# A change to a kernel

A Trainium2 kernel in raw Bass. Each change is traced through the code before it is run; then its result is given, and at the end why.

## The inputs

From the reference program:

~~~python
D_MODEL = 1024
BATCH = 1
SEQ = 2048
DEPTH = 1
HEAD_DIM = 64
A_HEADS = 8
B_HEADS = 8
B_KV_HEADS = 2
IDX_HEADS = 4
IDX_DIM = 64
TOPK_MAX = 256
WINDOW = 128
BLOCK = 128
N_BUCKETS = 32
MAX_DISTANCE = 128
D_FF = 3072
CONV_W = 3
LN_EPS = 1e-5
ALPHA = (2 * DEPTH) ** 0.25
BETA = (8 * DEPTH) ** -0.25
A_Q = A_HEADS * HEAD_DIM
A_KV = HEAD_DIM
IDX_Q = IDX_HEADS * IDX_DIM
IDX_K = IDX_DIM
IDX_W = IDX_HEADS
B_Q = B_HEADS * HEAD_DIM
B_KV = B_KV_HEADS * HEAD_DIM
GATE = 2 * D_MODEL
IN_SIZES = (A_Q, A_KV, A_KV, IDX_Q, IDX_K, IDX_W, B_Q, B_KV, B_KV, GATE)
IN_VALUE_SLOTS = (2, 8)
D_IN = sum(IN_SIZES)
SPLIT_POINTS = tuple(int(c) for c in np.cumsum(IN_SIZES)[:-1])
kernel_name = "hybrid_dsa_swa_sink_gated_deepnorm"
_drawn_inputs = setup_inputs
def setup_inputs(seed: int = 0) -> dict:
    key = jax.random.key(seed)
    ks = jax.random.split(key, 16)
    f32 = jnp.float32
    nrm = lambda k, shape, s: jax.random.normal(k, shape, f32) * s
    col_scale = jnp.concatenate([
        jnp.full((n,), BETA if idx in IN_VALUE_SLOTS else 1.0, f32)
        for idx, n in enumerate(IN_SIZES)])
    return {
        "x": nrm(ks[0], (BATCH, SEQ, D_MODEL), 1.0),
        "w_in": nrm(ks[1], (DEPTH, D_MODEL, D_IN), D_MODEL ** -0.5) * col_scale,
        "w_pa": nrm(ks[2], (DEPTH, A_Q, D_MODEL), A_Q ** -0.5 * BETA),
        "w_pb": nrm(ks[3], (DEPTH, B_Q, D_MODEL), B_Q ** -0.5 * BETA),
        "w_o": nrm(ks[4], (DEPTH, D_MODEL, D_MODEL), D_MODEL ** -0.5 * BETA),
        "attn_sinks": nrm(ks[5], (DEPTH, B_HEADS), 0.5),
        "rel_bias": nrm(ks[6], (N_BUCKETS, A_HEADS + B_HEADS), 0.5),
        "ln1_g": 1.0 + nrm(ks[7], (DEPTH, D_MODEL), 0.02),
        "ln1_b": nrm(ks[8], (DEPTH, D_MODEL), 0.02),
        "w_up": nrm(ks[9], (DEPTH, D_MODEL, 2 * D_FF), D_MODEL ** -0.5 * BETA),
        "conv_w": nrm(ks[10], (DEPTH, CONV_W, 2 * D_FF), CONV_W ** -0.5),
        "conv_b": nrm(ks[11], (DEPTH, 2 * D_FF), 0.02),
        "w_down": nrm(ks[12], (DEPTH, D_FF, D_MODEL), D_FF ** -0.5 * BETA),
        "ln2_g": 1.0 + nrm(ks[13], (DEPTH, D_MODEL), 0.02),
        "ln2_b": nrm(ks[14], (DEPTH, D_MODEL), 0.02),
    }
def setup_inputs(seed=0):
    import zlib
    import numpy as np
    out = dict(_drawn_inputs(seed))
    spreads = {}
    factors = {'w_pa': 4.281,
     'w_pb': 3.557,
     'w_o': 2.741,
     'attn_sinks': 29.528,
     'rel_bias': 7.048,
     'ln1_g': 7.754,
     'ln1_b': 8.184,
     'conv_b': 8.0,
     'ln2_g': 7.512,
     'ln2_b': 7.876}
    for name, (base, spread) in spreads.items():
        noise = np.random.default_rng([zlib.crc32(name.encode()), seed]).standard_normal(out[name].shape)
        drawn = base * np.exp(spread * noise) if base else spread * noise
        out[name] = __import__('jax').numpy.asarray(drawn.astype(out[name].dtype))
    for name, factor in factors.items():
        out[name] = (out[name] * factor).astype(out[name].dtype)
    return out
~~~

## The kernel

This version passes the check below. Parts that the changes do not touch are left out, as marked.

~~~python
from contextlib import ExitStack
import concourse.bass as bass
from concourse import mybir
ALU = mybir.AluOpType
ACT = mybir.ActivationFunctionType
AX = mybir.AxisListType
F32 = mybir.dt.float32
F32R = mybir.dt.float32r
BF16 = mybir.dt.bfloat16
I32 = mybir.dt.int32
P = 128
SEQ, DM, DH = 2048, 1024, 64
NB = SEQ // P
KT = DM // P
HEADS = 8
QW = HEADS * P
# ... lines 17 to 23 left out
C_QA, C_KA, C_QI, C_KI, C_WI, C_QB, C_KB, C_VB, C_G = 0, 512, 640, 896, 960, 964, 1476, 1604, 1732
D_IN = C_G + 2 * DM
NEG = -1.0e30
LOW = -3.0e38
CH = 512
NCH = SEQ // CH
# ... lines 30 to 41 left out
    def sb(self, name, shape, dt):
        return self.ctx.enter_context(self.nc.sbuf_tensor(f"{self.name}_{name}", shape, dt))
    def ps(self, name, shape, dt=F32):
# ... lines 45 to 56 left out
def stage_front(nc, xt, w_idx, w_main, rel, onehot, zt, mask, bands, ident, sca, khh, near, nearq, kva):
    with Stage(nc, "frt") as s:
# ... lines 59 to 79 left out
        wi = s.sb("wi", [P, NB, IDX_HEADS], F32)
# ... lines 81 to 89 left out
        row = first("row", [16, 2, BAND], F32)
# ... lines 91 to 106 left out
        S = {n: s.sem(n) for n in names}
# ... lines 108 to 111 left out
        work = [(n, c, min(CH, (n + 1) * P - c * CH)) for n in range(FIRST, NB) for c in range(-(-(n + 1) * P // CH))]
        upto = [sum(1 for n, c, w in work if n < 4 * (k + 1)) for k in range(NCH)]
# ... lines 114 to 186 left out
        def _(sp):
# ... lines 188 to 200 left out
            def store(j):
# ... lines 202 to 204 left out
                sp.dma_start(zt[r0:r0 + P, c0:c0 + CH], out[:, j % RO, :]).then_inc(S[f"st{j % RO}"], 16)
            def fetch():
# ... lines 207 to 210 left out
                sp.dma_start(kva[:], zt[C_KA:C_KA + P, :]).then_inc(S["pre"], 16)
                sp.wait_ge(S["sta"], 16 * HALF)
                sp.wait_ge(S["bst"], 32)
                for kind in range(2):
                    src = bass.AP(tensor=bands.tensor, offset=(16 + 8 * kind) * P * BAND + P - 1,
                                  ap=[[BAND - 1, P], [P * BAND, HEADS], [1, 2 * P]])
                    sp.dma_start(nearq[:, kind], src).then_inc(S["pre"], 16)
                    for step in range(2):
                        src = bass.AP(tensor=bands.tensor, offset=(8 * kind) * P * BAND + P - 1 + P * step,
                                      ap=[[BAND - 1, P], [P * BAND, HEADS], [1, P]])
                        sp.dma_start(near[:, kind, step, :].rearrange("p (h q) -> p h q", h=HEADS), src).then_inc(S["pre"], 16)
# ... lines 222 to 237 left out
            for m in range(2):
                sp.dma_start(bands[m], row[:, m, :].rearrange("h (o d) -> h o d", o=1)
                             .broadcast_to([16, P, BAND])).then_inc(S["bst"], 16)
# ... lines 241 to 335 left out
        def _(dve):
            n_dv = 0
            def link(ins):
                nonlocal n_dv
                n_dv += 1
                ins.then_inc(S["dv"], 1)
                return n_dv
# ... lines 343 to 372 left out
            def begin():
                dve.wait_ge(S["dg"], M)
                dve.wait_ge(S["limd"], NA + 1 + TURNS)
                for i in range(M):
# ... lines 377 to 379 left out
                    link(dve.tensor_scalar((gt, eq)[i % 2][:, 0:w], scores(i), 0.0, 0.0, ALU.is_ge, ALU.add, accum_out=cnt[:, i:i + 1]))
                dve.wait_ge(S["dv"], n_dv)
                dve.wait_ge(S["dv"], link(dve.tensor_scalar(neg[:], cnt[:], TOPK - 0.5, None, ALU.is_lt)))
                link(dve.tensor_scalar(step[:], neg[:], -2.0, 1.0, ALU.mult, ALU.add))
                dve.wait_ge(S["dv"], link(dve.tensor_scalar(neg1[:], neg[:], 1.0, None, ALU.mult)))
                link(dve.tensor_scalar(thr[:], neg1[:], 31, None, ALU.logical_shift_left))
                link(dve.tensor_copy(side[:, 0:ND], step[:, 0:ND]))
                link(dve.tensor_scalar(side[:, ND:M], step[:, ND:M], -1.0, None, ALU.mult))
                dve.wait_ge(S["dv"], n_dv)
                assert n_dv == dv_base
            def turn(t):
                v = link(dve.tensor_tensor(cand[:], thr[:], bits[:, t:t + 1].broadcast_to([P, M]), ALU.bitwise_or))
                assert v == dv_cand + PER * t
                dve.wait_ge(S["dv"], v)
                for i in range(ND):
# ... lines 395 to 397 left out
                    link(dve.tensor_scalar((gt, eq)[i % 2][:, 0:w], scores(i), cand[:, i:i + 1].bitcast(F32), 0.0,
# ... lines 399 to 401 left out
                dve.wait_ge(S["dv"], link(dve.tensor_tensor(dif[:], cnt[:], lim[:], ALU.subtract)))
                dve.wait_ge(S["dv"], link(dve.tensor_tensor(dif[:], dif[:], side[:], ALU.mult)))
                dve.wait_ge(S["dv"], link(dve.tensor_scalar(okm[:], dif[:], 0.0, -1.0, ALU.is_lt, ALU.add)))
                dve.wait_ge(S["dv"], link(dve.scalar_tensor_tensor(thr[:], okm[:], bits[:, t:t + 1], thr[:], ALU.bitwise_and, ALU.bitwise_or)))
            def adjust():
                assert n_dv == dv_turns
                dve.wait_ge(S["adj"], 1)
                for i in range(ND, M):
# ... lines 410 to 412 left out
                    link(dve.tensor_scalar((gt, eq)[i % 2][:, 0:w], scores(i), thr[:, i:i + 1].bitcast(F32), 0.0,
                                           ALU.is_gt, ALU.add, accum_out=cnt[:, i:i + 1]))
                dve.wait_ge(S["dv"], n_dv)
                v = link(dve.scalar_tensor_tensor(up1[:, ND:M], cnt[:, ND:M], TOPK - 0.5, step[:, ND:M], ALU.is_ge, ALU.mult))
                assert v == dv_above
                dve.wait_ge(S["adj"], 2)
            def keep(i):
                w = (blocks[i] + 1) * P
                src, t = scores(i), thr[:, i:i + 1].bitcast(F32)
                link(dve.tensor_scalar(eq[:, 0:w], src, t, None, ALU.is_equal))
                dve.wait_ge(S["dv"], link(dve.tensor_scalar(gt[:, 0:w], src, t, 0.0, ALU.is_gt, ALU.add, accum_out=cnt[:, i:i + 1])))
                link(dve.tensor_scalar(need[:, i:i + 1], cnt[:, i:i + 1], -1.0, float(TOPK), ALU.mult, ALU.add))
                dve.wait_ge(S["dv"], link(dve.tensor_tensor_scan(rank[:, 0:w], eq[:, 0:w], eq[:, 0:w], 0.0, ALU.add, ALU.max)))
                dve.wait_ge(S["dv"], link(dve.scalar_tensor_tensor(sel[:, 0:w], rank[:, 0:w], need[:, i:i + 1], eq[:, 0:w], ALU.is_le, ALU.mult)))
                dve.wait_ge(S["dv"], link(dve.tensor_tensor(sel[:, 0:w], sel[:, 0:w], gt[:, 0:w], ALU.add)))
# ... lines 428 to 450 left out
                    accumulate(j)
                    if j == len(work) - 1:
                        begin()
                elif op == "turn":
                    turn(j)
                elif op == "adjust":
                    adjust()
                elif op == "keep":
                    keep(j)
        @block.tensor
        def _(pe):
            def column(c, t, k):
                f0, w = t * P, min(P, WI - t * P)
                if t == 0 and k % 4 == 0:
                    pe.wait_ge(S["xld"], 2 * c + k // 4 + 1)
                    pe.wait_ge(S["iwl"], k // 4 + 1)
                if k == 0 and c:
                    pe.wait_ge(S["iq"], 3 * (c - 1) + t + 1)
                ins = split3(pe, acc[0:w, t, :], ih[:, k, f0:f0 + w], il[:, k, f0:f0 + w], xh[:, c % 2, k, :], xl[:, c % 2, k, :],
                             k == 0, k == KT - 1)
                if k == KT - 1:
                    ins.then_inc(S["cm"], 1)
            def score(g):
                n, c, w = work[g]
                q, n0 = n // 4, n % 4 * P
                pe.wait_ge(S["iq"], 3 * (q + 1))
                if g == 0:
                    pe.wait_ge(S["tev"], 1)
                for h in range(IDX_HEADS):
                    if g:
                        pe.wait_ge(S["rd"], IDX_HEADS * (g - 1) + h + 1)
                    pe.matmul(dots[:, h, 0:w], qst[:, q % 2, h, n0:n0 + P], khh[:, c * CH:c * CH + w], start=True, stop=False)
                    pe.matmul(dots[:, h, 0:w], qst[:, q % 2, h, n0:n0 + P], klo[:, c * CH:c * CH + w],
                              start=False, stop=True).then_inc(S["dm"], 1)
            def main(j, k):
                l, a = items[j]
                r = l % RW
                if k == 0:
                    pe.wait_ge(S["wld"], l + 1)
                    if x_load[j] < 4:
                        pe.wait_ge(S["xld"], 2 * (x_load[j] + 1))
                    else:
                        pe.wait_ge(S["xlp"], 2 * (x_load[j] - 3))
                    if j < 3:
                        pe.wait_ge(S["iq"], 3 * (NCH - 1) + j + 1)
                    elif j == 3:
                        pe.wait_ge(S["wiv"], NCH)
                    else:
                        pe.wait_ge(S["ev"], j - 3)
                ins = split3(pe, acc[:, j % 4, :], wh[:, r, k, :], wl[:, r, k, :], xh[:, a % 2, k, :], xl[:, a % 2, k, :],
                             k == 0, k == KT - 1)
                if k == KT - 1:
                    ins.then_inc(S["mm"], 1)
            for op, j, k in plan:
                if op == "col":
                    column(j, k // KT, k % KT)
                elif op == "tab":
                    pe.wait_ge(S["tl"], 48)
                    for m in range(2):
                        ins = pe.matmul(dots[0:16, m, 0:BAND], val[0:65, :], oh[0:65, m, :], start=True, stop=True)
                    ins.then_inc(S["tab"], 1)
                elif op == "wt":
                    pe.wait_ge(S["iev"], 3 * (j + 1))
                    if j:
                        pe.wait_ge(S["wiv"], j)
                    for n in range(4):
                        ins = pe.transpose(acc[:, 3, n * IDX_HEADS:(n + 1) * IDX_HEADS], wt[:, n * P:(n + 1) * P],
                                           ident[0:IDX_HEADS, 0:IDX_HEADS])
                    ins.then_inc(S["tr"], 1)
                elif op == "score":
                    score(j)
                elif op == "main":
                    main(j, k)
# ... lines 524 to 530 stand in the diff
        index = {b: i for i, b in enumerate(seq)}
        pairs = [2 if kind else n + 1 for kind, n in seq]
        first = [sum(pairs[:b]) for b in range(len(seq) + 1)]
        steps = [(b, i) for b in range(len(seq)) for i in range(pairs[b])]
        kr = s.sb("raw", [P, 2, QW], F32)
        qst = s.sb("qst", [P, NQ, QW], F32R)
        q2 = s.sb("q2", [P, NQ, QW], F32R)
        khh = s.sb("khh", [P, SEQ], F32R)
        klo = s.sb("klo", [P, SEQ], F32R)
        vhi = s.sb("vhi", [P, NB, P], F32R)
        vlo = s.sb("vlo", [P, NB, P], F32R)
        kbr = s.sb("kbr", [P, 2, 2, 2, P], F32)
        vbr = s.sb("vbr", [P, 2, 2, P], F32)
        khb, klb, vhb, vlb = (s.sb(n, [P, 6, 2, P], F32R) for n in ("khb", "klb", "vhb", "vlb"))
        bhi = s.sb("bhi", [P, 2, 2, QW], F32R)
        blo = s.sb("blo", [P, 2, 2, QW], F32R)
        bq = s.sb("bq", [P, 2, HEADS, 2 * P], BF16)
        msk = s.sb("msk", [P, 3, SEQ], BF16)
        cm = s.sb("cm", [P, 2 * P], BF16)
        cms = s.sb("cms", [P, P], BF16)
        idb = s.sb("idb", [P, P], BF16)
        idr = s.sb("idr", [P, P], F32R)
        nid = s.sb("nid", [P, P], F32)
# ... lines 554 to 561 stand in the diff
        ov = s.ps("ov", [P, QW])
        banks = stp[:].rearrange("p a b -> p (a b)")
        names = ("lsn", "rnd", "kr", "kdone", "tp", "tpe", "vdone", "bhd", "bld", "c0", "c1", "c2", "cst",
                 "lq0", "lq1", "lm0", "lm1", "lm2", "lb0", "lb1", "qr", "qd", "kh", "kd", "vt", "vh", "vd", "sqd", "sqr", "dvl",
                 "dgd", "nm", "q2d", "std", "ex", "ph", "pl", "pv", "eva", "evd", "rc", "yd", "st0", "st1")
        S = {n: s.sem(n) for n in names}
        block = s.block()
        def tops_of(b):
            kind, n = seq[b]
            if kind:
                return [(h, 0) for h in range(0, HEADS, 2)]
            return [(h, c) for h in range(HEADS) for c in range(-(-(n + 1) * P // CH))]
        plan, later, pend = [], [], []
        for b, (kind, n) in enumerate(seq):
            pend.append([("q", b, 0)] + ([("kv", b, 0), ("vt", b, 0)] if kind else [])
                        + [("top", b, x) for x in tops_of(b)] + [("max", b, 0), ("spread", b, 0), ("spread", b, 1)])
        tick, nl, nv = 0, 0, 0
        asked, peaked, spread_at = {}, {}, {}
        def is_ready(op, b):
            n = seq[b][1]
            if op == "q":
                return b == len(asked) and (not asked or tick > asked[b - 1])
            if op == "kv":
                return n < 2 or nv >= first[index[1, n - 2] + 1]
            if op == "max":
# ... lines 587 to 592 stand in the diff
            cur = steps[nl][0] if nl < len(steps) else len(seq)
            for b in range(min(len(seq), cur + NQ)):
                while pend[b] and left > 0.3 and is_ready(pend[b][0][0], b):
                    op, _, x = pend[b].pop(0)
                    if op == "q" or op == "kv":
                        asked[b] = tick
                        plan.append((op, b, x))
                        continue
                    room.append((op, b, x))
                    if op == "max":
                        peaked[b] = tick
                    elif op == "spread":
                        spread_at[b] = tick
                        left -= 0.5
                    elif op == "vt":
                        left = 0.0
                    else:
                        left -= 0.2 + (0.5 if seq[b][0] else min(CH, (seq[b][1] + 1) * P - x[1] * CH) / 1024.0)
            can = nl < len(steps) and not pend[steps[nl][0]] and spread_at[steps[nl][0]] + 1 < tick
            if can:
                plan.append(("logits", *steps[nl]))
                nl += 1
            plan += room[:1]
            if nv < (nl - LAG if can else nl):
                b, i = steps[nv]
                plan.append(("values", b, (i, 0)))
                plan += room[1:2]
                plan.append(("values", b, (i, 1)))
                plan += room[2:]
                nv += 1
                if i == pairs[b] - 1:
                    plan.append(("finish", b, 0))
                    later += [("invert", b, a) for a in range(4)] + [("scale", b, 0)]
            else:
                plan += room[1:]
            plan += later[:2]
            later = later[2:]
            tick += 1
        plan += later
        users, where = [], {}
        for op, b, x in plan:
            if op in ("top", "spread", "vt"):
                where[(op, b, x)] = len(users)
                users.append((op, b, x))
        tops = [u for u in users if u[0] == "top"]
        top_no = {u: i for i, u in enumerate(tops)}
        top_end = [1 + max(top_no[("top", b, x)] for x in tops_of(b)) for b in range(len(seq))]
        q_order = [b for op, b, x in plan if op == "q"]
        assert q_order == list(range(len(seq)))
        @block.sync
        def _(sp):
            def load_queries(b):
                kind, n = seq[b]
                c0 = C_QB if kind else C_QA
                if b >= 2:
                    sp.wait_ge(S["qd"], b - 1)
                for half in range(2):
                    sp.dma_start(kr[half * DH:(half + 1) * DH, b % 2, :].rearrange("p (h q) -> p h q", h=HEADS),
                                 zt[c0:c0 + HEADS * DH, n * P:(n + 1) * P].rearrange("(h d) q -> d h q", d=DH)
                                 ).then_inc(S[f"lq{b % 2}"], 16)
                if not kind and n >= 2:
                    i = masked.index(n)
# ... lines 655 to 677 stand in the diff
                    sp.dma_start(yt[kind, :, n * P:(n + 1) * P].rearrange("(a p) q -> p a q", p=P), y[:, b % 2]).then_inc(S[f"st{b % 2}"], 16)
            sp.wait_ge(S["st0"], 16 * NB)
            sp.wait_ge(S["st1"], 16 * NB)
        @block.gpsimd
        def _(pool):
            pool.memset(kbr[:], 0.0).then_inc(S["c1"], 1)
            pool.memset(vbr[:], 0.0).then_inc(S["c1"], 1)
            pool.memset(f32(klo[:]), 0.0).then_inc(S["c0"], 1)
            pool.memset(f32(klb[:]), 0.0).then_inc(S["c0"], 1)
            pool.memset(f32(khb[:]), 0.0).then_inc(S["c0"], 1)
            pool.memset(f32(vhi[:, :, DH:P]), 1.0).then_inc(S["c2"], 1)
            pool.memset(f32(vlo[:, :, DH:P]), 0.0).then_inc(S["c2"], 1)
            pool.memset(f32(vhb[:, :, :, DH:P]), 1.0).then_inc(S["c2"], 1)
            pool.memset(f32(vhb[:, 5, :, 0:DH]), 0.0).then_inc(S["c2"], 1)
            pool.memset(f32(vlb[:, :, :, DH:P]), 0.0).then_inc(S["c2"], 1)
            pool.memset(f32(vlb[:, 5, :, 0:DH]), 0.0).then_inc(S["c2"], 1)
            pool.memset(f32(ones[:]), 1.0).then_inc(S["c2"], 1)
            pool.memset(cms[:], NEG).then_inc(S["c2"], 1)
            pool.memset(cm[:], 0.0).then_inc(S["c0"], 1)
            pool.wait_ge(S["c0"], 4)
            pool.affine_select(out=cm[:], in_=cm[:], pattern=[[-1, 2 * P]], compare_op=ALU.is_ge, fill=NEG,
                               base=P, channel_multiplier=1).then_inc(S["c2"], 1)
            pool.wait_ge(S["c2"], 9)
            pool.memset(cms[:, 0:1], 0.0).then_inc(S["c2"], 1)
            pool.wait_ge(S["c2"], 10)
            pool.memset(f32(klo[DH:DH + 1]), 1.0).then_inc(S["c2"], 1)
            pool.wait_ge(S["c2"], 11)
            pool.memset(f32(klb[DH:DH + 1]), 1.0).then_inc(S["c2"], 1)
            pool.wait_ge(S["c2"], 12)
            for op, b, x in plan:
                if op == "logits":
                    k = first[b] + x
                    pool.wait_ge(S["ph"], k + 1)
                    pool.tensor_tensor(plo[:, k % PS, :], pf[:, k % PS, :], f32(phi[:, k % PS, :]), ALU.subtract).then_inc(S["pl"], 1)
                elif op == "scale":
                    pool.wait_ge(S["eva"], b + 1)
                    pool.wait_ge(S["evd"], b + 1)
                    pool.wait_ge(S["rc"], 4 * (b + 1))
                    pool.tensor_tensor(y[:, b % 2], y[:, b % 2], den[:, b % 2], ALU.mult).then_inc(S["yd"], 1)
        @block.scalar
        def _(act):
            def round_near(kind):
                if kind:
                    act.wait_ge(S["rnd"], 3)
                act.activation(bhi[:, kind], near[:, kind], ACT.Copy).then_inc(S["bhd"], 1)
            for half in range(2):
                act.activation(khh[half * DH:(half + 1) * DH], kva[0:DH], ACT.Copy).then_inc(S["kr"], 1)
            def queries(b):
                act.wait_ge(S[f"lq{b % 2}"], 32 * (b // 2 + 1))
                if b >= NQ:
                    act.wait_ge(S["std"], first[b - NQ + 1])
                act.activation(qst[:, b % NQ, :], kr[:, b % 2, :], ACT.Copy, scale=SCALE).then_inc(S["qr"], 1)
                act.activation(q2[0:DH, b % NQ, :], kr[0:DH, b % 2, :], ACT.Copy, scale=SCALE).then_inc(S["qr"], 1)
            def window_keys(n):
                act.wait_ge(S[f"lb{n % 2}"], 96 * (n // 2 + 1))
                act.wait_ge(S["c0"], 3)
                if n >= 2:
                    act.wait_ge(S["std"], first[index[1, n - 2] + 1])
                act.activation(khb[:, n % 2], kbr[:, n % 2, 0], ACT.Copy)
                act.activation(khb[:, 2 + n % 3], kbr[:, n % 2, 1], ACT.Copy).then_inc(S["kh"], 1)
            def window_values(n):
                act.wait_ge(S["vt"], n + 1)
                if n >= 2:
                    act.wait_ge(S["pv"], first[index[1, n - 2] + 1])
                src = sq[:, where[("vt", index[1, n], 0)] % 2, 0:2 * P].rearrange("p (v g d) -> p v g d", v=2, g=2)
                act.activation(vhb[:, n % 2, :, 0:DH], src[:, 0], ACT.Copy)
                act.activation(vhb[:, 2 + n % 3, :, 0:DH], src[:, 1], ACT.Copy).then_inc(S["vh"], 1)
            def exponential(k):
                act.wait_ge(S["std"], k + 1)
                if k == 0:
                    act.wait_ge(S["bld"], 2)
                    act.wait_ge(S["rnd"], 3)
                if k >= PS:
# ... lines 751 to 753 left out
                act.activation(phi[:, k % PS, :], pf[:, k % PS, :], ACT.Copy).then_inc(S["ph"], 1)
            def evict(b):
                act.wait_ge(S["pv"], first[b + 1])
                if b >= 2:
                    act.wait_ge(S[f"st{b % 2}"], 16 * (b // 2))
                oe = ov[:, 0:CH].rearrange("p (a e q) -> p a e q", a=2, e=2)
                for e in range(2):
                    rows = slice(e * DH, (e + 1) * DH)
                    act.activation(den[rows, b % 2, 0:2], oe[DH:P, :, e, :], ACT.Copy)
                    last = act.activation(y[rows, b % 2, 0:2], oe[0:DH, :, e, :], ACT.Copy)
                last.then_inc(S["eva"], 1)
            def round_values():
                for t in range(4):
                    act.wait_ge(S["tp"], t + 1)
                    src = banks[:, t * CH:(t + 1) * CH].rearrange("p (n c) -> p n c", n=4)
                    act.activation(vhi[:, 4 * t:4 * t + 4, 0:DH], src[:, :, DH:P], ACT.Copy).then_inc(S["tpe"], 1)
            for op, b, x in plan:
                if op == "q":
                    queries(b)
                    if b == 0:
                        round_near(0)
                        round_values()
                    elif b == 1:
                        round_near(1)
                elif op == "kv":
                    window_keys(seq[b][1])
                elif op == "vt":
                    window_values(seq[b][1])
                elif op == "logits":
                    exponential(first[b] + x)
                elif op == "spread":
                    act.wait_ge(S["nm"], 2 * b + x + 1)
                    act.activation(q2[DH:P, b % NQ, x * CH:(x + 1) * CH], sq[DH:P, where[(op, b, x)] % 2, :], ACT.Copy).then_inc(S["q2d"], 1)
                elif op == "finish":
                    evict(b)
        @block.vector
        def _(dve):
            links = 0
            def link(ins):
                nonlocal links
                links += 1
                ins.then_inc(S["dvl"], 1)
                dve.wait_ge(S["dvl"], links)
            def low_near(kind):
                dve.wait_ge(S["bhd"], kind + 1)
                dve.tensor_tensor(blo[:, kind], near[:, kind], f32(bhi[:, kind]), ALU.subtract).then_inc(S["bld"], 1)
            def low_values():
                for t in range(4):
                    dve.wait_ge(S["tpe"], t + 1)
                    src = banks[:, t * CH:(t + 1) * CH].rearrange("p (n c) -> p n c", n=4)
                    dve.tensor_tensor(vlo[:, 4 * t:4 * t + 4, 0:DH], src[:, :, DH:P], f32(vhi[:, 4 * t:4 * t + 4, 0:DH]),
                                      ALU.subtract).then_inc(S["vdone"], 1)
            for kind in range(2):
                dve.tensor_copy(bq[:, kind], nearq[:, kind]).then_inc(S["rnd"], 1)
            dve.tensor_copy(idb[:], ident[:]).then_inc(S["cst"], 1)
            dve.tensor_copy(idr[:], ident[:]).then_inc(S["cst"], 1)
            dve.tensor_scalar(nid[:], ident[:], -1.0, None, ALU.mult).then_inc(S["cst"], 1)
            dve.tensor_copy(irep[:].rearrange("p (a b) -> p a b", a=4),
                            ident[:].rearrange("p (a b) -> p a b", a=1).broadcast_to([P, 4, P])).then_inc(S["cst"], 1)
            dve.wait_ge(S["lsn"], 16)
            dve.tensor_copy(near[0:1, 1, 1, :].rearrange("p (h q) -> p h q", h=HEADS),
                            snk[0:1].rearrange("p (h o) -> p h o", o=1).broadcast_to([1, HEADS, P])).then_inc(S["rnd"], 1)
            dve.wait_ge(S["c0"], 3)
            dve.wait_ge(S["kr"], 1)
            dve.tensor_tensor(klo[0:DH], kva[0:DH], f32(khh[0:DH]), ALU.subtract).then_inc(S["kdone"], 1)
            dve.wait_ge(S["cst"], 4)
            dve.wait_ge(S["c2"], 12)
            def top(b, x):
                kind, n = seq[b]
                h, c = x
                i = top_no[("top", b, x)]
                k = where[("top", b, x)] % 2
# ... lines 826 to 832 stand in the diff
                if n >= 2:
                    r = masked.index(n)
                    dve.wait_ge(S[f"lm{r % 3}"], 16 * (r // 3 + 1))
                    m = msk[:, r % 3, c * CH:c * CH + w]
                else:
                    m = cm[:, P - n * P:2 * P]
# ... lines 839 to 857 stand in the diff
                dve.wait_ge(S["pv"], first[b + 1])
                if b >= 2:
                    dve.wait_ge(S[f"st{b % 2}"], 16 * (b // 2))
                oe = ov[:, CH:QW].rearrange("p (a e q) -> p a e q", a=2, e=2)
                for e in range(2):
                    rows = slice(e * DH, (e + 1) * DH)
                    dve.tensor_copy(den[rows, b % 2, 2:4], oe[DH:P, :, e, :])
                    last = dve.tensor_copy(y[rows, b % 2, 2:4], oe[0:DH, :, e, :])
                last.then_inc(S["evd"], 1)
            for op, b, x in plan:
                kind, n = seq[b]
                if op == "q":
                    dve.wait_ge(S["qr"], 2 * (b + 1))
                    dve.scalar_tensor_tensor(qst[DH:P, b % NQ, :], kr[DH:P, b % 2, :], SCALE, f32(qst[DH:P, b % NQ, :]),
                                             ALU.mult, ALU.subtract).then_inc(S["qd"], 1)
                    if b == 0:
                        low_near(0)
                        low_values()
                    elif b == 1:
                        low_near(1)
                elif op == "kv":
                    dve.wait_ge(S["kh"], n + 1)
                    dve.tensor_tensor(klb[0:DH, n % 2], kbr[0:DH, n % 2, 0], f32(khb[0:DH, n % 2]), ALU.subtract)
                    dve.tensor_tensor(klb[0:DH, 2 + n % 3], kbr[0:DH, n % 2, 1], f32(khb[0:DH, 2 + n % 3]), ALU.subtract).then_inc(S["kd"], 1)
                elif op == "vt":
                    src = sq[:, where[(op, b, x)] % 2, 0:2 * P].rearrange("p (v g d) -> p v g d", v=2, g=2)
                    dve.wait_ge(S["vh"], n + 1)
                    dve.tensor_tensor(vlb[:, n % 2, :, 0:DH], src[:, 0], f32(vhb[:, n % 2, :, 0:DH]), ALU.subtract)
                    dve.tensor_tensor(vlb[:, 2 + n % 3, :, 0:DH], src[:, 1], f32(vhb[:, 2 + n % 3, :, 0:DH]), ALU.subtract).then_inc(S["vd"], 1)
                elif op == "top":
                    top(b, x)
                elif op == "max":
                    negmax(b)
                elif op == "finish":
                    evict(b)
                elif op == "invert":
                    if x < 2:
                        dve.wait_ge(S["eva"], b + 1)
                    else:
                        dve.wait_ge(S["evd"], b + 1)
                    dve.reciprocal(den[:, b % 2, x], den[:, b % 2, x]).then_inc(S["rc"], 1)
        @block.tensor
        def _(pe):
            for t in range(4):
                for j in range(4):
                    n = 4 * t + j
                    last = pe.transpose(banks[:, n * P:(n + 1) * P], kva[:, n * P:(n + 1) * P], ident[:])
                last.then_inc(S["tp"], 1)
            pe.wait_ge(S["kr"], 2)
            pe.wait_ge(S["rnd"], 2)
            pe.wait_ge(S["cst"], 4)
            def bank(u):
                r = where[u]
                if r >= 2:
                    op, b, x = users[r - 2]
                    if op == "top":
                        pe.wait_ge(S["sqr"], top_no[users[r - 2]] + 1)
                    elif op == "spread":
                        pe.wait_ge(S["q2d"], 2 * b + x + 1)
                    else:
                        pe.wait_ge(S["vd"], seq[b][1] + 1)
                return r % 2
            def top(b, x):
                kind, n = seq[b]
                h, c = x
                r = bank(("top", b, x))
                pe.wait_ge(S["qd"], b + 1)
                q = qst[:, b % NQ, :]
                if kind:
                    pe.wait_ge(S["kd"], n + 1)
                    w = P * min(2, n + 1)
                    for e in range(2):
                        o = 2 * P * e
                        if n:
                            pe.matmul(sq[:, r, o:o + P], q[:, (h + e) * P:(h + e + 1) * P], khb[:, 2 + (n - 1) % 3, h // 4, :], start=True, stop=False)
                            pe.matmul(sq[:, r, o:o + P], idb[:], bq[:, 1, h + e, 0:P], start=False, stop=True)
                        pe.matmul(sq[:, r, o + w - P:o + w], q[:, (h + e) * P:(h + e + 1) * P], khb[:, n % 2, h // 4, :], start=True, stop=False)
                        last = pe.matmul(sq[:, r, o + w - P:o + w], idb[:], bq[:, 1, h + e, P:2 * P], start=False, stop=True)
                else:
                    lo, w = c * CH, min(CH, (n + 1) * P - c * CH)
                    a = max(lo, (n - 1) * P)
                    last = pe.matmul(sq[:, r, 0:w], q[:, h * P:(h + 1) * P], khh[:, lo:lo + w], start=True, stop=a >= lo + w)
                    if a < lo + w:
                        off = a - (n - 1) * P
                        last = pe.matmul(sq[:, r, a - lo:w], idb[:], bq[:, 0, h, off:off + lo + w - a], start=False, stop=True)
                last.then_inc(S["sqd"], 1)
            def operands(b, i):
                kind, n = seq[b]
# ... lines 946 to 950 left out
            def logits(b, i):
                kind, n = seq[b]
# ... lines 953 to 955 left out
                if kind:
                    pe.wait_ge(S["kd"], n + 1)
# ... lines 958 to 985 left out
            def values(b, i, g):
                k = first[b] + i
                kind, n = seq[b]
# ... lines 989 to 1006 left out
            for op, b, x in plan:
                if op == "top":
                    top(b, x)
                elif op == "vt":
                    n = seq[b][1]
                    r = bank((op, b, x))
                    pe.wait_ge(S[f"lb{n % 2}"], 96 * (n // 2 + 1))
                    for v in range(2):
                        last = pe.transpose(sq[:, r, v * P:(v + 1) * P], vbr[:, n % 2, v, :], ident[:])
                    last.then_inc(S["vt"], 1)
                elif op == "spread":
# ... lines 1018 to 1020 left out
                    pe.matmul(sq[:, r, :], ones[:], dg[:, x * CH:(x + 1) * CH], start=True, stop=True).then_inc(S["nm"], 1)
# ... lines 1022 to 1025 left out
def stage_tail(nc, x, zt, yt, w_pa, w_pb, w_o, ln1_g, ln1_b, x1, w_up, conv_w, conv_b, w_down, ln2_g, ln2_b, ident, out):
    with Stage(nc, "tl") as s:
# ... lines 1028 to 1072 left out
        S = {n: s.sem(n) for n in names}
# ... lines 1074 to 1092 left out
        def _(sp):
            def load_unit(u):
# ... lines 1095 to 1101 left out
                for a in range(2):
                    r0 = C_G + a * DM + m * P
                    sp.dma_start(sg[:, u % R, a, :], zt[r0:r0 + P, q * TQ:(q + 1) * TQ]).then_inc(gl[u % R], 16)
# ... lines 1105 to 1134 left out
            for q in range(NQ):
                for m in range(KT):
# ... lines 1137 to 1139 left out
                    if q == 0:
# ... lines 1141 to 1143 left out
                        elif m < 6:
                            sp.dma_start(gb1[:, m - 4, :], (ln1_g, ln1_b)[m - 4].broadcast_to([P, DM])).then_inc(S["gb1"], 16)
# ... lines 1146 to 1165 left out
            sp.wait_ge(S["mo"], NB)
# ... lines 1167 to 1174 left out
            for i, v in enumerate((ln2_g, ln2_b)):
                sp.dma_start(gb2[:, i, :], v.broadcast_to([P, DM])).then_inc(S["gb2"], 16)
# ... lines 1177 to 1205 left out
        def _(act):
# ... lines 1207 to 1241 left out
            def round_x(q, g):
                b, half = g // 2, g % 2
                act.wait_ge(S["tr"], q * 2 * TB + g + 1)
                act.activation(xh[:, 4 * half:4 * half + 4, b * P:(b + 1) * P],
# ... lines 1246 to 1262 left out
            act.wait_ge(S["mo"], NB)
# ... lines 1264 to 1284 left out
        def _(dve):
            links = 0
            def link(ins):
                nonlocal links
                links += 1
                ins.then_inc(S["dvl"], 1)
                dve.wait_ge(S["dvl"], links)
# ... lines 1292 to 1311 left out
            def spread_of(o, stat, mv, b, done):
                for i in range(2):
                    last = dve.bn_stats(stat[:, b, i, :], o[:, i * CH:(i + 1) * CH])
                link(last)
                link(dve.bn_aggr(mv[:, b, :], stat[:, b]))
# ... lines 1317 to 1325 left out
            def norm1(q, t):
                v, o = TB * q + t, xr[:, t, :]
                dve.wait_ge(S["pw1"], v + 1)
                link(dve.scalar_tensor_tensor(o, o, mv1[:, t, 0:1], gb1[:, 0, :], ALU.subtract, ALU.mult))
# ... lines 1330 to 1338 left out
            def low_x(q, g):
                b, half = g // 2, g % 2
                dve.wait_ge(S["xhd"], q * 2 * TB + g + 1)
                dst = slice(4 * half, 4 * half + 4)
                dve.tensor_tensor(xl[:, dst, b * P:(b + 1) * P], ps[:, g % 4, :].rearrange("p (j f) -> p j f", j=4),
                                  f32(xh[:, dst, b * P:(b + 1) * P]), ALU.subtract).then_inc(S["xld"], 1)
            def conv(k, a):
# ... lines 1346 to 1353 left out
                link(dve.scalar_tensor_tensor(o[:, 1:TH], src[:, 0:TH - 1], w1, o[:, 1:TH], ALU.mult, ALU.add))
# ... lines 1355 to 1376 left out
            def norm2(q, b):
                o = acc[q % 2][:, b, :]
                dve.wait_ge(S["pw2"], q * TB + b + 1)
                link(dve.scalar_tensor_tensor(o, o, mv2[:, b, 0:1], gb2[:, 0, :], ALU.subtract, ALU.mult))
# ... lines 1381 to 1463 left out
        def _(pool):
            pool.wait_ge(S["mhd"], 1)
            for v in range(NB):
# ... lines 1467 to 1469 left out
            for v in range(NB):
# ... lines 1471 to 1473 left out
                if v > NB - TB:
# ... lines 1475 to 1478 left out
        def _(pe):
            def turn(q, g):
                b, half = g // 2, g % 2
                k = q * NS
                if half == 0:
# ... lines 1484 to 1488 left out
                for j in range(4):
                    kk = 4 * half + j
# ... lines 1491 to 1532 left out
            def fall(q, g, ch, blocks):
# ... lines 1534 to 1537 left out
                if p == 0:
                    pe.wait_ge(S["rd1"], NB)
# ... lines 1540 to 1607 left out
def build(nc, x, xt, w_idx, w_main, w_pa, w_pb, w_o, attn_sinks, rel_bias, ln1_g, ln1_b, w_up, conv_w, conv_b, w_down, ln2_g, ln2_b,
          onehot, out):
    zt = nc.dram_tensor("zt", (D_IN, SEQ), F32).ap()
    mask = nc.dram_tensor("mask", (NB, P, SEQ), BF16).ap()
    bands = nc.dram_tensor("bands", (2, 16, P, BAND), F32).ap()
    yt = nc.dram_tensor("yt", (2, HEADS * DH, SEQ), F32).ap()
# ... lines 1614 to 1619 left out
    with nc.sbuf_tensor("ident", [P, P], F32) as ident:
# ... lines 1621 to 1630 left out
        near, nearq = alias(("near", [P, 2, 2, QW], F32), ("nearq", [P, 2, HEADS, 2 * P], F32))
        pf, = alias(("pf", [P, 4, QW], F32))
        plo, phi, dg = alias(("plo", [P, 4, QW], F32R), ("phi", [P, 4, QW], F32R), ("dg", [P, QW], F32R))
        with nc.sbuf_tensor("area", [P, area], F32):
# ... lines 1635 to 1637 left out
            with nc.sbuf_tensor("strip", [P, SEQ], F32):
                stage_front(nc, xt, w_idx, w_main, rel_bias, onehot, zt, mask, bands, ident, sca, khh, near, nearq, kva)
                stage_attend(nc, zt, mask, attn_sinks[0], yt, ident, near, nearq, kva, pf, plo, phi, dg, y, den)
        stage_tail(nc, x[0], zt, yt, w_pa[0], w_pb[0], w_o[0], ln1_g, ln1_b, x1, w_up[0], conv_w[0], conv_b[0], w_down[0], ln2_g, ln2_b,
# ... lines 1642 to 1662 left out
def kernel(**inputs):
# ... lines 1664 to 1669 left out
    for name in _INS:
        a = _np.ascontiguousarray(inputs[name])
        if name == "w_in":
            wide = _np.concatenate([a[0, :, :C_QI], a[0, :, C_QB:]], axis=1)
            parts = {"xt": inputs["x"].reshape(NCH, CH, KT, P).transpose(0, 3, 2, 1),
# ... lines 1675 to 1690 left out
~~~

## The check

Each version is built for the chip and then run in the instruction-level simulator with its race detector on. The run must end, and the outputs must be finite and agree with the reference within bounds. A version can fail by a data race, a semaphore race, a deadlock, NaN or inf, wrong values, a read of memory that it has not written, or a refusal by the build. The simulator fills memory that was never written with NaN and refuses most reads of bytes that still belong to an earlier tile.

## Change 1, to the kernel above

~~~diff
--- before.py
+++ after.py
@@ -524,7 +524,7 @@
 def stage_attend(nc, zt, mask, sinks, yt, ident, near, nearq, kva, pf, plo, phi, dg, y, den):
     with Stage(nc, "att") as s:
         NQ, PS, LAG = 4, 4, 3
-        order = "1 4 8 12 w 0 w 15 w 2 w 14 w 3 w 13 w 5 w 11 w 6 w 10 w 7 w 9 w w w w".split()
+        order = "1 3 6 9 w 0 12 w w 15 w w 14 w w 13 w 2 11 w w 10 w 4 w 8 w 5 w w 7 w".split()
         near_blocks = iter(range(NB))
         seq = [(1, next(near_blocks)) if o == "w" else (0, int(o)) for o in order]
         masked = [n for kind, n in seq if not kind and n >= 2]
@@ -554,8 +554,8 @@
         irep = s.sb("irep", [P, CH], BF16)
         ones = s.sb("ones", [P, P], F32R)
         junk = s.sb("junk", [P, 2, CH], BF16)
-        mx = s.sb("mx", [P, HEADS, NCH], F32)
-        mm8 = s.sb("mm8", [P, HEADS], F32)
+        mx = s.sb("mx", [P, 2, HEADS, NCH], F32)
+        mm8 = s.sb("mm8", [P, 2, HEADS], F32)
         snk = s.sb("snk", [P, HEADS], F32)
         sq = s.ps("sq", [P, 2, CH])
         stp = s.ps("stp", [P, 2, QW])
@@ -587,6 +587,8 @@
                 return b == 0 or b - 1 in spread_at and not pend[b - 1]
             if op == "spread":
                 return tick >= peaked[b] + 2
+            if op == "top" and b >= 2 and b - 2 not in peaked:
+                return False
             return tick >= asked[b] + 2
         while nv < len(steps):
             room, left = [], 2.2
@@ -655,23 +657,27 @@
                     if i >= 3:
                         sp.wait_ge(S["std"], first[index[0, masked[i - 3]] + 1])
                     sp.dma_start(msk[:, i % 3, 0:(n + 1) * P], mask[n, :, 0:(n + 1) * P]).then_inc(S[f"lm{i % 3}"], 16)
-                if kind:
-                    if n >= 2:
-                        sp.wait_ge(S["kd"], n - 1)
-                        sp.wait_ge(S["vt"], n - 1)
-                    t0 = n * P
-                    for v in range(2):
-                        for half in range(2):
-                            sp.dma_start(kbr[half * DH:(half + 1) * DH, n % 2, v, :, v:P],
-                                         zt[C_KB:C_KB + P, t0 + v:t0 + P].rearrange("(g d) t -> d g t", g=2)).then_inc(S[f"lb{n % 2}"], 16)
-                        sp.dma_start(vbr[:, n % 2, v, v:P], zt[C_VB:C_VB + P, t0 + v:t0 + P]).then_inc(S[f"lb{n % 2}"], 16)
+            def load_near(n):
+                if n >= 2:
+                    sp.wait_ge(S["kd"], n - 1)
+                    sp.wait_ge(S["vt"], n - 1)
+                t0 = n * P
+                for v in range(2):
+                    for half in range(2):
+                        sp.dma_start(kbr[half * DH:(half + 1) * DH, n % 2, v, :, v:P],
+                                     zt[C_KB:C_KB + P, t0 + v:t0 + P].rearrange("(g d) t -> d g t", g=2)).then_inc(S[f"lb{n % 2}"], 16)
+                    sp.dma_start(vbr[:, n % 2, v, v:P], zt[C_VB:C_VB + P, t0 + v:t0 + P]).then_inc(S[f"lb{n % 2}"], 16)
             load_queries(0)
             sp.dma_start(snk[:], sinks.rearrange("(o h) -> o h", o=1).broadcast_to([P, HEADS])).then_inc(S["lsn"], 16)
+            load_queries(1)
             sp.wait_ge(S["c1"], 2)
-            load_queries(1)
+            load_near(0)
+            load_near(1)
             for op, b, x in plan:
                 if op == "q" and b + 2 < len(seq):
                     load_queries(b + 2)
+                elif op == "vt" and seq[b][1] + 2 < NB:
+                    load_near(seq[b][1] + 2)
                 elif op == "scale":
                     kind, n = seq[b]
                     sp.wait_ge(S["yd"], b + 1)
@@ -826,7 +832,7 @@
                 dve.wait_ge(S["sqd"], i + 1)
                 if kind:
                     w = P * min(2, n + 1)
-                    dve.tensor_reduce(mm8[:, h:h + 2], sq[:, k, :].rearrange("p (a b) -> p a b", a=2)[:, :, 0:w],
+                    dve.tensor_reduce(mm8[:, b % 2, h:h + 2], sq[:, k, :].rearrange("p (a b) -> p a b", a=2)[:, :, 0:w],
                                       AX.X, ALU.max).then_inc(S["sqr"], 1)
                     return
                 w = min(CH, (n + 1) * P - c * CH)
@@ -839,19 +845,19 @@
                 if i >= 2:
                     dve.wait_ge(S["sqr"], i - 1)
                 dve.tensor_tensor_reduce(junk[:, i % 2, 0:w], sq[:, k, 0:w], m, 1.0, 4 * NEG, ALU.add, ALU.max,
-                                         mx[:, h, c:c + 1]).then_inc(S["sqr"], 1)
+                                         mx[:, b % 2, h, c:c + 1]).then_inc(S["sqr"], 1)
             def negmax(b):
                 kind, n = seq[b]
                 dve.wait_ge(S["sqr"], top_end[b])
                 if kind:
-                    link(dve.tensor_tensor(mm8[:], mm8[:], snk[:], ALU.max))
+                    link(dve.tensor_tensor(mm8[:, b % 2], mm8[:, b % 2], snk[:], ALU.max))
                 else:
-                    link(dve.tensor_reduce(mm8[:], mx[:, :, 0:-(-(n + 1) * P // CH)], AX.X, ALU.max))
+                    link(dve.tensor_reduce(mm8[:, b % 2], mx[:, b % 2, :, 0:-(-(n + 1) * P // CH)], AX.X, ALU.max))
                 if b:
                     dve.wait_ge(S["nm"], 2 * b)
                 dve.tensor_tensor(dg[:].rearrange("p (h q) -> p h q", h=HEADS),
                                   nid[:].rearrange("p (o q) -> p o q", o=1).broadcast_to([P, HEADS, P]),
-                                  mm8[:].rearrange("p (h o) -> p h o", o=1).broadcast_to([P, HEADS, P]),
+                                  mm8[:, b % 2].rearrange("p (h o) -> p h o", o=1).broadcast_to([P, HEADS, P]),
                                   ALU.mult).then_inc(S["dgd"], 1)
                 dve.wait_ge(S["dgd"], b + 1)
             def evict(b):
~~~

### Trace

1. The diff, in order.
   - `order` becomes a new 32-entry list.
   - `mx` becomes [P, 2, 8, 4] and `mm8` [P, 2, 8], both SBUF.
   - `is_ready` gains a "top" gate on `peaked`.
   - In the sync program, the `kbr`/`vbr` loads leave `load_queries` for `load_near(n)`. It is called for 0 and 1 up front and then at each "vt"; it uses `lb0/lb1`, `kd`, `vt`.
   - `load_queries(1)` moves ahead of the `c1` wait.
   - The DVE `top` and `negmax` index `mx`/`mm8` by `b % 2`.

2. The order list. Blocks by b: 0:1, 1:3, 2:6, 3:9, 4:w0, 5:0, 6:12, 7:w1, 8:w2, 9:15, 10:w3, 11:w4, 12:14, 13:w5, 14:w6, 15:13, 16:w7, 17:2, 18:11, 19:w8, 20:w9, 21:10, 22:w10, 23:4, 24:w11, 25:8, 26:w12, 27:5, 28:w13, 29:w14, 30:7, 31:w15. Numbers 0 to 15 occur once each and there are sixteen w, so `near_blocks` is exactly consumed and 16 stores fall on each of `st0`, `st1`. The final wait of 16*NB is met.

3. The mask ring. `masked` = 3, 6, 9, 12, 15, 14, 13, 2, 11, 10, 4, 8, 5, 7 at b = 1, 2, 3, 6, 9, 12, 15, 17, 18, 21, 23, 25, 27, 30. Load i waits `first[index[0, masked[i - 3]] + 1]` on `std`, and the sync queue meets it at the "q" of b-2. Could it wait for logits that themselves need a later load?
   - i=3: block 6, met at q(4), needs the logits of block 1. `range(min(len(seq), cur + NQ))` admits q(4) once cur is 1, so block 1's logits may still lie ahead in the plan. Until they finish, only what stands after q(4) in sync order is withheld: block 6's queries, `load_near(2)`, `load_queries(7)`. Block 6's q needs cur of at least 3, after block 1's logits. w0 uses `load_near(0)`, already issued. Block 5's queries were issued at q(3). No cycle.
   - i=4: q(7) has cur at least 4 and needs block 2. i=5: q(10), cur 7, needs 3. i=8: q(16), cur 13, needs 12. i=9: q(19), cur 16, needs 15. i=10: q(21), cur 18, needs 17. i=13: q(28), cur 25, needs 23. Every one is already planned.

4. Double buffering. Tops of b write `mx[:, b % 2, h, c:c + 1]` or `mm8[:, b % 2, h:h + 2]`. Can a top of b overwrite what negmax(b-2) still has to read? The gate `b >= 2 and b - 2 not in peaked` holds b's tops until "max" of b-2 is popped. Both go into `room` in that order, and `room[:1]`, `room[1:2]`, `room[2:]` keep it. On the DVE, negmax ends with `dve.wait_ge(S["dgd"], b + 1)`, so its reads are complete before the next instruction starts. Tops of b+1 that come before max(b) land in the other half. The question closes on the gate plus that wait.

5. Read-after-write in negmax: `dve.wait_ge(S["sqr"], top_end[b])`, where `top_end` is one past the largest `top_no` of b. Each top increments `sqr` once, in plan order, so interleaving with b+1 is counted correctly. The reduce and `tensor_tensor` on `mm8[:, b % 2]` pass through `link`, which waits. Shapes: `mx[:, b % 2, :, 0:k]` is [P, 8, k] reduced to [P, 8]; the dg operand is [P, 8] viewed as [P, 8, 1]. All are fp32 SBUF starting at partition 0. `junk[i % 2]` keeps its wait of `sqr` at i-1.

6. Can the planner stall? top(b) needs max(b-2); max(b) needs only `spread_at` and an empty `pend` of b-1, plus its own tops. All dependencies point to smaller b. "kv" of w n waits for the values of w n-2: w2 (b=8) needs block 4, w3 (10) needs 7, w14 (29) needs 26. Those are lower b, so progress continues.

7. `load_near` reuse of `kbr`/`vbr` slots. For w2, issued at "vt" of w0: waits `kd` >= 1 and `vt` >= 1. Readers of `kbr[:, 0]` are the two ACT copies (the second signals `kh`) and the two DVE subtractions. Does the ACT's first copy, which carries no increment, finish before the overwrite? The ACT queue is strict FIFO, as the Trainium skill says of ScalarE and VectorE; the increment sits on the second copy, and the DVE waits `kh` before reading. Reads of `vbr` by PE transposes end before `vt` increments; TensorE matmuls complete in program order. Middle trip w9: `kd`, `vt` >= 8, with w7's readers done. Last: vt of w13 loads w15; vt of w14 and w15 skip by `< NB`.

8. `lb` counting. Six DMAs of 16 make 96 per load, and readers wait `96 * (n // 2 + 1)`. Can load n+2 increment while a wait for n is open? ACT waits before `kh`, hence before `kd`; PE waits before `vt`. The new load starts after both, so no mixed increments.

9. Is each load issued before its consumer in plan order? kv of n requires n-2's values, and therefore its logits, which need `pend` empty, so vt of n-2 precedes it. Conversely the sync queue stops at vt(n) for `kd` n+1, whose kv stands earlier, and PE's vt, whose `bank` wait is on earlier users. Queries for any earlier q were issued two q's before. No wait points forward.

10. First loads. `c1` >= 2 still precedes `load_near(0)` and `(1)`, so the zero memsets of column 0 for v=1 are ordered before the DMAs. `load_queries(1)` touches `kr[:, 1]` and mask slot 0, neither memset by Pool; removing the wait ahead of it exposes nothing.

11. Key slots under closer windows. window_keys(n) overwrites `khb[n % 2]` and `khb[2 + n % 3]`; the latter was written by n-3 and last used by n-2. The wait on `std` for n-2 covers both. Values wait on `pv` for n-2 likewise. q slots b%4 wait `std` of b-4, and q(b) is planned with cur at least b-3.

12. Store ring with short blocks. evict(b) waits for the store of b-2, so "scale" of b-2 must precede "finish" of b. The tightest runs are 9, w0, 0: finish 3 at T-2, 4 at T, 5 at T+1. Scale 3 leaves `later` at T, ahead of finish 5. For 12, w1, w2: finish 6 at T, 8 at T+4, scale 6 at T+2. Both orders hold; other short runs are no denser.

13. Space: 160 extra bytes per partition; the total cannot be formed. The bodies of `logits` and `values` are left out, so their slot waits rest unseen.

14. Weighing: nothing printed fails. The riskiest new access is the reload of `kbr`/`vbr` from the "vt" position, closed by `sp.wait_ge(S["kd"], n - 1)` and `sp.wait_ge(S["vt"], n - 1)`; next is the halved `mx`, closed by the `peaked` gate. The forecast is a pass.

Verdict before the run: it passes the check (chance of passing: 86 in 100).

### Result

The version passed the check. It also gave the right result on a Trainium2 chip.

## Why change 1 passed

A near version failed with a data race:

~~~text
RaceCondition: Single-core race (core 0)
READ(att_mx) without proper synchronization with prior op WRITE(att_mx) which is DVE instruction #1419, but this READ is only synchronized with DVE instructions through #1418.
[cut]
~~~

From that version to this one:

~~~diff
--- before.py
+++ after.py
@@ -555,6 +555,6 @@
         ones = s.sb("ones", [P, P], F32R)
         junk = s.sb("junk", [P, 2, CH], BF16)
-        mx = s.sb("mx", [P, HEADS, NCH], F32)
-        mm8 = s.sb("mm8", [P, HEADS], F32)
+        mx = s.sb("mx", [P, 2, HEADS, NCH], F32)
+        mm8 = s.sb("mm8", [P, 2, HEADS], F32)
         snk = s.sb("snk", [P, HEADS], F32)
         sq = s.ps("sq", [P, 2, CH])
@@ -588,4 +588,6 @@
             if op == "spread":
                 return tick >= peaked[b] + 2
+            if op == "top" and b >= 2 and b - 2 not in peaked:
+                return False
             return tick >= asked[b] + 2
         while nv < len(steps):
@@ -831,5 +833,5 @@
                 if kind:
                     w = P * min(2, n + 1)
-                    dve.tensor_reduce(mm8[:, h:h + 2], sq[:, k, :].rearrange("p (a b) -> p a b", a=2)[:, :, 0:w],
+                    dve.tensor_reduce(mm8[:, b % 2, h:h + 2], sq[:, k, :].rearrange("p (a b) -> p a b", a=2)[:, :, 0:w],
                                       AX.X, ALU.max).then_inc(S["sqr"], 1)
                     return
@@ -844,17 +846,17 @@
                     dve.wait_ge(S["sqr"], i - 1)
                 dve.tensor_tensor_reduce(junk[:, i % 2, 0:w], sq[:, k, 0:w], m, 1.0, 4 * NEG, ALU.add, ALU.max,
-                                         mx[:, h, c:c + 1]).then_inc(S["sqr"], 1)
+                                         mx[:, b % 2, h, c:c + 1]).then_inc(S["sqr"], 1)
             def negmax(b):
                 kind, n = seq[b]
                 dve.wait_ge(S["sqr"], top_end[b])
                 if kind:
-                    link(dve.tensor_tensor(mm8[:], mm8[:], snk[:], ALU.max))
+                    link(dve.tensor_tensor(mm8[:, b % 2], mm8[:, b % 2], snk[:], ALU.max))
                 else:
-                    link(dve.tensor_reduce(mm8[:], mx[:, :, 0:-(-(n + 1) * P // CH)], AX.X, ALU.max))
+                    link(dve.tensor_reduce(mm8[:, b % 2], mx[:, b % 2, :, 0:-(-(n + 1) * P // CH)], AX.X, ALU.max))
                 if b:
                     dve.wait_ge(S["nm"], 2 * b)
                 dve.tensor_tensor(dg[:].rearrange("p (h q) -> p h q", h=HEADS),
                                   nid[:].rearrange("p (o q) -> p o q", o=1).broadcast_to([P, HEADS, P]),
-                                  mm8[:].rearrange("p (h o) -> p h o", o=1).broadcast_to([P, HEADS, P]),
+                                  mm8[:, b % 2].rearrange("p (h o) -> p h o", o=1).broadcast_to([P, HEADS, P]),
                                   ALU.mult).then_inc(S["dgd"], 1)
                 dve.wait_ge(S["dgd"], b + 1)
~~~

The place most easily broken is `negmax(b)`. It waits `dve.wait_ge(S["sqr"], top_end[b])`, which covers the tops up to the last of block b, while the planner can place tops of b+1 ahead of "max" of b.

In the near version every long-range block wrote one `mx[:, h, c:c + 1]`, and `negmax` read `mx[:, :, ...]`. The message fits: the READ of `att_mx` is synchronized through DVE #1418, but #1419 had also written it. Likely #1419 is a `tensor_tensor_reduce` of a later block; the message gives neither block nor plan position.

Here that top writes the other half, `mx[:, b % 2, h, c:c + 1]`. Tops of b+2 would return to the same half, but `if op == "top" and b >= 2 and b - 2 not in peaked:` keeps them behind "max" of b, which ends with `dve.wait_ge(S["dgd"], b + 1)`. `mm8` is split alike in `negmax`.

The rule is in the code and the message: the wait must cover every earlier writer of the bytes read. The Trainium skill agrees that the automatic DRAIN after every VectorE op does not make a same-engine read-after-write safe. Both the check and a chip run passed; the near version on a chip is not run.

The trace in hindsight. Step 4 decided it: the other half for b+1 and the `peaked` gate for b+2, with step 5 counting `sqr`. Step 3 is false in "block 6's queries": `load_queries(6)` issues both `kr` DMAs before the mask wait, so what that wait withholds is block 6's mask load and whatever follows it. Its no-cycle conclusion stands. Step 7 takes "strict FIFO" as completion order for two ACT copies; the Trainium skill states it of the queue. The check reported no race there, which settles nothing about that order on the chip. Step 13 rightly leaves the hidden slot waits of `logits` and `values` open; the pass covers those in the simulator.

To carry over. When a planner may issue the next block's writers before this block's reader, check that the reader's wait covers every earlier writer of its bytes, and that the later blocks' writers are kept off them, here by alternate halves plus an order gate.
